# A change to a kernel

A Trainium2 kernel in raw Bass. Each change is traced through the code before it is run; then its result is given, and at the end why.

## The inputs

From the reference program:

~~~python
D_MODEL = 1024
BATCH = 1
SEQ = 256
DEPTH = 2
GRID_W = 64
CTX_LEN = 256
D_MIX = D_MODEL
GROUP_W = D_MIX // 4
GLA_HEADS = 4
GLA_DV = GROUP_W // GLA_HEADS
GLA_DK = GLA_DV // 2
GLA_QK_W = GLA_HEADS * GLA_DK
GLA_GATE_RANK = 16
GLA_GATE_NORM = 16.0
GLA_CHUNK = 64
CONF_WIDTH = 31
SC_WIDTH = 3
POOL_WINDOWS = (2, 4, 8, 16)
POOL_GROUPS = 4
POOL_GW = GROUP_W // POOL_GROUPS
N_GROUPS = 4
EXPERTS_PER_GROUP = 8
N_EXPERTS = N_GROUPS * EXPERTS_PER_GROUP
TOP_K_INNER = 2
D_EXPERT = D_MODEL // 2
MOE_BLOCK = 256
NORM_EPS = 1e-6
IN_SPLITS = (GLA_QK_W, GLA_QK_W, GROUP_W, GROUP_W, GLA_GATE_RANK, GLA_GATE_RANK,
             2 * GROUP_W, GROUP_W, GROUP_W, GROUP_W, GROUP_W)
N_IN = 2 * GLA_QK_W + 2 * GLA_GATE_RANK + 8 * GROUP_W
kernel_name = 'hybrid_parallel_group_flow_block'
_drawn_inputs = setup_inputs
def setup_inputs(seed: int = 0) -> dict:
    key = jax.random.key(seed)
    keys = iter(jax.random.split(key, 32))
    def rnd(shape, scale):
        return jax.random.normal(next(keys), shape, jnp.float32) * scale
    L, D = DEPTH, D_MODEL
    return {
        'x': rnd((BATCH, SEQ, D), 1.0),
        'c': rnd((BATCH, D), 1.0),
        'ctx': rnd((BATCH, CTX_LEN, D), 1.0),
        'c_ctx': rnd((D,), 1.0),
        'w_mod': rnd((L, D, 6 * D), 0.5 * D ** -0.5),
        'b_mod': rnd((L, 6 * D), 0.02),
        'g_norm1': 1.0 + rnd((L, D), 0.05),
        'g_norm2': 1.0 + rnd((L, D), 0.05),
        'w_in': rnd((L, D, N_IN), D ** -0.5),
        'gla_w_gate_f': rnd((L, GLA_GATE_RANK, GLA_QK_W), GLA_GATE_RANK ** -0.5),
        'gla_b_gate_f': rnd((L, GLA_QK_W), 0.1),
        'gla_w_gate_b': rnd((L, GLA_GATE_RANK, GLA_QK_W), GLA_GATE_RANK ** -0.5),
        'gla_b_gate_b': rnd((L, GLA_QK_W), 0.1),
        'gla_g_out': 1.0 + rnd((L, GROUP_W), 0.05),
        'conf_w_dw': rnd((L, CONF_WIDTH, GROUP_W), CONF_WIDTH ** -0.5),
        'conf_b_dw': rnd((L, GROUP_W), 0.02),
        'conf_ln_g': 1.0 + rnd((L, GROUP_W), 0.05),
        'conf_ln_b': rnd((L, GROUP_W), 0.02),
        'sc_w_dw': rnd((L, SC_WIDTH, GROUP_W), SC_WIDTH ** -0.5),
        'pool_w': rnd((L, POOL_GROUPS, POOL_GW, POOL_GW), POOL_GW ** -0.5),
        'pool_scale': 1.0 + rnd((L, GROUP_W), 0.1),
        'w_out': rnd((L, D_MIX, D), D_MIX ** -0.5),
        'router_w_group': rnd((L, D, N_GROUPS), D ** -0.5),
        'router_b_group': rnd((L, N_GROUPS), 0.01),
        'router_w_expert': rnd((L, D, N_EXPERTS), D ** -0.5),
        'router_b_expert': rnd((L, N_EXPERTS), 0.01),
        'expert_w_in': rnd((L, N_EXPERTS, D, 2 * D_EXPERT), D ** -0.5),
        'expert_w_out': rnd((L, N_EXPERTS, D_EXPERT, D), D_EXPERT ** -0.5),
        'g_final': 1.0 + rnd((D,), 0.05),
    }
def setup_inputs(seed=0):
    import zlib
    import numpy as np
    out = dict(_drawn_inputs(seed))
    spreads = {}
    factors = {'c_ctx': 2.983,
     'gla_w_gate_f': 2.752,
     'gla_b_gate_f': 5.475,
     'gla_w_gate_b': 3.403,
     'gla_b_gate_b': 8.0,
     'gla_g_out': 5.184,
     'conf_b_dw': 5.134,
     'conf_ln_g': 5.796,
     'conf_ln_b': 21.34,
     'router_b_group': 14.404,
     'router_b_expert': 21.91,
     'pool_scale': 3.177}
    for name, (base, spread) in spreads.items():
        noise = np.random.default_rng([zlib.crc32(name.encode()), seed]).standard_normal(out[name].shape)
        drawn = base * np.exp(spread * noise) if base else spread * noise
        out[name] = jnp.asarray(drawn.astype(out[name].dtype))
    for name, factor in factors.items():
        out[name] = (out[name] * factor).astype(out[name].dtype)
    return out
~~~

## The kernel

This version passes the check below. Parts that the changes do not touch are left out, as marked.

~~~python
import numpy as np
from contextlib import ExitStack
import concourse.bass as bass
from concourse import mybir
ALU = mybir.AluOpType
ACT = mybir.ActivationFunctionType
F32 = mybir.dt.float32
BF16 = mybir.dt.bfloat16
I32 = mybir.dt.int32
U32 = mybir.dt.uint32
AX_X = mybir.AxisListType.X
P = 128
D = 1024
KT = D // P
DEPTH = 2
SEQ = 256
CTX = 256
XT_TILES = SEQ // P
TILES = (SEQ + CTX) // P
# ... lines 20 to 36 left out
NE = NG * EPG
# ... lines 38 to 40 left out
BLK = 32
QTR = D // 4
MAX_BLOCKS = 64
# ... lines 44 to 54 left out
def layer_tiles(l):
    return XT_TILES if l == DEPTH - 1 else TILES
CONST_COLS = {}
def _const_layout():
# ... lines 59 to 65 stand in the diff
        at += n
    return at
CONST_N = _const_layout()
INV = CONST_COLS["inv"][0]
TAIL = CONST_COLS["cum_f"][0]
TAIL_N = 2 * D
def constants():
    c = np.zeros((P, CONST_N), np.float32)
    def put(name, v):
        a, n = CONST_COLS[name]
        c[:, a:a + n] = v
# ... lines 77 to 93 left out
    put("rev32", NE - np.arange(NE)[None, :])
    thr = np.tile(BLK * np.arange(16.0), (P, 2, 1))
    thr[:, 0, 0] = -1.0
# ... lines 97 to 102 stand in the diff
    shift = np.zeros((P, DEPTH, NE + 1), np.float32)
    for l in range(DEPTH):
        moved = np.full(NE, min(e for e in range(NE) if e not in FIXED[l]), np.float32)
        for n, (e, at) in enumerate(FIXED[l].items()):
# ... lines 107 to 116 left out
    for g, win in enumerate(WINDOWS):
        parts = slice(64 * (g % 2), 64 * (g % 2) + 64)
# ... lines 119 to 124 left out
    nt = layer_tiles(l)
# ... lines 126 to 152 left out
    jobs = []
# ... lines 154 to 156 left out
        elif name in ("modT", "nextT"):
# ... lines 158 to 160 left out
        elif name in ("rms", "modu"):
# ... lines 162 to 167 left out
def psum_jobs(l, opened=False):
    nt = layer_tiles(l)
    jobs = []
# ... lines 171 to 193 left out
    jobs += scan_jobs(l, opened)
    more = l + 1 < DEPTH
# ... lines 196 to 202 stand in the diff
           ("lists",): 2,           ("tables",): 3}
class PsumJobs:
# ... lines 205 to 207 left out
        self.at = {k: i for i, k in enumerate(self.keys)}
# ... lines 209 to 217 left out
        self.next = 0
    def lay_out(self, order):
        held = {b: -1 for b in range(8)}
        for key in order:
            i = self.at[key]
            b = BANK_OF.get(key[1:], min(held, key=held.get))
            self.where[key], self.last[key] = b, held[b]
# ... lines 225 to 231 stand in the diff
        self.where[key] = (slot, self.count[slot])
def stream(l):
# ... lines 234 to 241 left out
def stream_slots(l):
    slots = [3, 0, 2, 1, 3, 1, 2, 3, 0] if l == 0 else [0, 1, 2, 3, 0]
# ... lines 244 to 259 stand in the diff
    ctx = ExitStack()
    with ctx:
        def sb(name, shape, dt=F32):
            return ctx.enter_context(nc.sbuf_tensor(name, shape, dt))
        def sem(name):
            return ctx.enter_context(nc.semaphore(name))
        SLOT = 4 * D
        ring = sb("ring", [P, 6 * SLOT])
        X = sb("resid", [P, TILES, D])
        gates = sb("gates", [P, 2, D])
        actT = sb("actT", [P, KT * TILES * P])
        work = sb("work", [P, 6144])
        states = sb("states", [P, SLOT])
# ... lines 273 to 281 left out
        cst = sb("cst", [P, TAIL + TAIL_N])
# ... lines 283 to 294 left out
        gtab = sb("gtab", [P, MAX_BLOCKS + 4], I32)
# ... lines 296 to 300 left out
        banks = ctx.enter_context(nc.psum_tensor("bank", [P, 8, 512], F32))
        PS = [banks[:, i, :] for i in range(8)]
        hd = nc.dram_tensor("h_rows", [4 * TILES * P, QTR], F32, kind="Internal").ap()
        gd = nc.dram_tensor("gate_rows", [2 * 2 * DEPTH, D], F32, kind="Internal").ap()
        def const(name, parts=P):
            a, n = CONST_COLS[name]
            return cst[0:parts, a:a + n]
        def cut(t, a, n, dt=None):
            v = t[:, a:a + n]
            return v if dt is None else v.bitcast(dt)
        def bc(ap, axis, n):
            v = ap.unsqueeze(axis)
            shape = list(v.shape)
            shape[axis] = n
            return v.broadcast_to(shape)
        ident = const("ident")
        ones = const("ones")
        slot = [ring[:, s * SLOT:(s + 1) * SLOT] for s in range(6)] + [states[:, :], work[:, 6144 - SLOT:], actT[:, :],
# ... lines 319 to 327 stand in the diff
            return [slot[s][:, D * k:D * (k + 1)] for k in range(4)]
        aT = actT[:, :].rearrange("p (k t) -> p k t", k=KT)
# ... lines 330 to 341 left out
        qbd = scb
        S = states[:, :].rearrange("p (i c n) -> p i c n", i=2, c=NCH)
# ... lines 344 to 352 stand in the diff
        raw = msb[:, 0:256]
        xeT = msb[:, 256:512].rearrange("p (i n) -> p i n", i=2)
# ... lines 355 to 363 left out
        sm = Small()
# ... lines 365 to 368 left out
        warm = sm(1)
        dec = sm(2 * NCH).rearrange("p (i c) -> p i c", i=2)
        mt = sm(2 * KT).rearrange("p (v k) -> p v k", v=2)
# ... lines 372 to 378 stand in the diff
        blk = sm(2 * TILES).rearrange("p (j t) -> p j t", j=2)
        place = sm(2 * TILES).rearrange("p (j t) -> p j t", j=2)
        l32 = [work[:, 2048 + 128 * i:2176 + 128 * i].rearrange("p (t n) -> p t n", t=TILES) for i in range(6)]
# ... lines 382 to 391 left out
        mine = [lgT[:, 256 * j:256 * (j + 1)].rearrange("p (t s) -> p t s", t=TILES) for j in range(2)]
        first = work[:, 2048:2304].rearrange("p (t s) -> p t s", t=TILES)
        inblk = work[:, 3584:4096].rearrange("p (n b) -> p n b", b=MAX_BLOCKS)
# ... lines 395 to 401 stand in the diff
        s_in = [sem("x_loaded"), sem("ctx_loaded")]
        s_mpar = [sem(f"modulation_params_loaded{l}") for l in range(DEPTH)]
# ... lines 404 to 411 left out
        s_dve, s_act, s_pool = sem("vector_step"), sem("scalar_step"), sem("pool_step")
# ... lines 413 to 419 left out
        s_xn = sem("normed")
# ... lines 421 to 435 left out
        s_hd = sem("h_rows_stored")
# ... lines 437 to 443 left out
        s_tab = sem("gather_table_ready")
        s_iota = sem("iota_loaded")
        b_names = ("indices", "staged", "transposed", "tokens_ready", "hidden", "hidden_sb", "hidden_T", "silu",
# ... lines 447 to 452 stand in the diff
        s_mark = sem("pool_goes_on")
        s_paced = sem("stream_goes_on")
# ... lines 455 to 458 left out
        jobs = PsumJobs([j for l in range(DEPTH) for j in psum_jobs(l)])
        jobs.lay_out([k for l in range(DEPTH) for k, _ in psum_jobs(l, opened=True)])
# ... lines 461 to 469 left out
        def take(eng, l, *key):
            i = jobs.at[(l,) + key]
            eng.wait_ge(made, i + 1)
            return PS[jobs.where[(l,) + key]]
        def done(ins, who, l, *key):
            i = jobs.at[(l,) + key]
            jobs.taken[who].append(i)
            assert jobs.taken[who] == sorted(jobs.taken[who]) and jobs.upto[i][who] == len(jobs.taken[who]), key
            return ins.then_inc(read_a if who == "A" else read_d, 1)
        def got(eng, who, l, *key):
            eng.wait_ge(read_a if who == "A" else read_d, jobs.upto[jobs.at[(l,) + key]][who])
# ... lines 481 to 487 left out
        def norm_base(l, n):
            return sum(TILES + LAYER_T[i] for i in range(l)) + TILES * n
# ... lines 490 to 505 left out
        def state_in(d, c):
            n = ORDER[d].index(c)
# ... lines 508 to 513 stand in the diff
            logit = take(dve, l, "routerT")[:, 0:nt * (NE + NG)].rearrange("p (t n) -> p t n", t=nt)
            lg, le = logit[:, :, NE:], logit[:, :, 0:NE]
# ... lines 516 to 530 left out
            for top, (v, oh) in enumerate(((v1, oh1), (v2, oh2))):
# ... lines 532 to 535 left out
                link(tt(oh, t2, bc(cm, 2, NE), ALU.is_equal))
                if top == 0:
                    link(stt(lm, oh, -4.0 * BIG, lm, ALU.mult, ALU.add))
# ... lines 539 to 545 stand in the diff
            ins = ts(cnt[0:NE, 0:16], thr, bank[0:NE, 0:1], None, ALU.is_lt)
            done(ins, "D", l, "cnt")
# ... lines 548 to 551 left out
            ts(key_rows, const("ident", NE)[:, 0:NE], order_key[0:NE, :], None, ALU.mult).then_inc(s_key, 1)
# ... lines 553 to 562 left out
            ts(slots_ahead, place_of[:, 0:NE], place_of[:, NE:NE + 1], float(BLK), ALU.is_gt, ALU.mult).then_inc(s_nb, 1)
# ... lines 564 to 570 left out
            link(red(pos[:, 1, 0:nt], t2, ALU.add))
            at, bk, sl = [z[:, :, 0:nt] for z in (pos, blk, place)]
            for j in range(2):
# ... lines 574 to 579 stand in the diff
            ts(at_place, const("block", NE)[:, 0:PLACES], ahead_of[0:NE, 0:1], cnt[0:NE, 0:1], ALU.is_equal,
               ALU.mult).then_inc(s_onl, 1)
            link(ts(bk, at, 1.0 / BLK, -0.484375, ALU.mult, ALU.add))
# ... lines 583 to 607 left out
            if more:
                done(dve.tensor_copy(xtab[0:1, 0:3 * PLACES + 1], bank[0:1, 0:3 * PLACES + 1]), "D", l, "lists")
                got(dve, "D", l, "lists")
                dve.sem_inc(s_xt, 1)
            else:
                done(dve.tensor_copy(xrow[0:1, 0:3 * PLACES + 2], bank[0:1, 0:3 * PLACES + 2]), "D", l, "lists")
# ... lines 614 to 622 left out
                link(ts(row(turns), row(turns), WRITTEN_OUT // 3 + 1.0, None, ALU.max))
                tt(row(first_at), row(first_at), pad, ALU.add)
                link(stt(row(in_all), row(turns), 3.0, row(in_all), ALU.mult, ALU.add))
# ... lines 626 to 634 stand in the diff
            if l + 1 < DEPTH:
                for h in range(2):
                    quarter(l + 1, 2 + h, l, "nextT", 1, h)
        def blocks_before(eng, at):
            return eng.value_load(xtab[0:1, bass.ds(at, 1)], min_val=1, max_val=MAX_BLOCKS)
        def blocks_in_all(eng):
            return eng.value_load(xtab[0:1, 3 * PLACES:3 * PLACES + 1], min_val=ALWAYS, max_val=MAX_BLOCKS)
        def blocks_of(eng, at):
            n = eng.value_load(xtab[0:1, bass.ds(at + PLACES, 1)], min_val=1, max_val=SEQ * 2 // BLK)
            first = eng.value_load(xtab[0:1, bass.ds(at, 1)], min_val=0, max_val=MAX_BLOCKS)
# ... lines 645 to 649 left out
        def load_modulation(eng, l):
            b = t_in["b_mod"][l].rearrange("(i p k) -> p i k", p=P, k=KT)
            eng.dma_start(bmod[:, :, :], b).then_inc(s_mpar[l], 16)
            eng.dma_start(gnorm[:, :], t_in["g_norm2"][l].rearrange("(p k) -> p k", k=KT)).then_inc(s_mpar[l], 16)
        def load_params(eng, l):
            n = 0
            def ld(o, i):
                nonlocal n
                eng.dma_start(o, i).then_inc(s_par[l], 16)
                n += 1
            row = lambda name: t_in[name][l:l + 1, :]
            ld(vecs[0:CONF_K, :], t_in["conf_w_dw"][l])
            ld(vecs[V_CB:V_CB + 1, :], row("conf_b_dw"))
            ld(vecs[V_LG:V_LG + 1, :], row("conf_ln_g"))
            ld(vecs[V_LB:V_LB + 1, :], row("conf_ln_b"))
            ld(vecs[V_SC:V_SC + SC_K, :], t_in["sc_w_dw"][l])
            ld(vecs[V_PS:V_PS + 1, :], row("pool_scale"))
            ld(wgate[0:RANK, 0:QK_W], t_in["gla_w_gate_f"][l])
            ld(wgate[RANK:2 * RANK, QK_W:2 * QK_W], t_in["gla_w_gate_b"][l])
            ld(wgate[2 * RANK:2 * RANK + 1, 0:QK_W], row("gla_b_gate_f"))
            ld(wgate[2 * RANK:2 * RANK + 1, QK_W:2 * QK_W], row("gla_b_gate_b"))
            ld(gout[:, :], row("gla_g_out").broadcast_to([P, GROUP_W]))
            for g in range(4):
                h = 64 * (g % 2)
                ld(poolw[h:h + 64, g // 2, h:h + 64], t_in["pool_w"][l, g])
            ld(wrt[:, :, 0:NE], t_in["router_w_expert"][l].rearrange("(p k) n -> p k n", k=KT))
            ld(wrt[:, :, NE:], t_in["router_w_group"][l].rearrange("(p k) n -> p k n", k=KT))
            for g in (0, 64):
                ld(rbias[g:g + NE, :], t_in["router_b_expert"][l:l + 1, :].rearrange("o n -> n o"))
                ld(rbias[g + NE:g + NE + NG, :], t_in["router_b_group"][l:l + 1, :].rearrange("o n -> n o"))
            assert n == N_PAR, n
        xg_clear = []
        block = ctx.enter_context(nc.Block())
        @block.sync
        def _(sp):
            sp.dma_start(craw[:, 0, :], t_in["c"][0].rearrange("(p k) -> p k", k=KT)).then_inc(s_c, 16)
            sp.dma_start(craw[:, 1, :], t_in["c_ctx"].rearrange("(p k) -> p k", k=KT)).then_inc(s_c, 16)
            sp.dma_start(X[:, 0:XT_TILES, :], t_in["x"][0].rearrange("(t p) d -> p t d", p=P)).then_inc(s_in[0], 16)
            sp.dma_start(X[:, XT_TILES:, :], t_in["ctx"][0].rearrange("(t p) d -> p t d", p=P)).then_inc(s_in[1], 16)
            for l in range(DEPTH):
                def half_chunk(s, h):
                    e, c = [k for k, v in HELD[l].items() if v == s][0]
                    if c == 2:
                        src = ewout[e + NE * l:e + NE * l + 1, :, 2 * h:2 * h + 2, :].rearrange("o p k n -> (o p) k n")
                    else:
                        src = ewin[e + NE * l:e + NE * l + 1, c, :, 2 * D * h:2 * D * (h + 1)]
                        src = src.rearrange("o p (k n) -> (o p) k n", k=2)
                    sp.dma_start(halves(s)[h], src).then_inc(slot_ready[s], 16)
                for local, key in enumerate(stream(l)):
                    s, _ = chunks.where[key]
                    n = key[2]
                    if local >= (2 if l else 6):
                        sp.wait_ge(slot_ready[chunks.where[stream(l)[local - 2]][0]],
                                   chunks.where[stream(l)[local - 2]][1])
                    if local >= 4:
                        before = max(i for i in range(local) if stream_slots(l)[i] == s)
                        sp.wait_ge(made, jobs.at[last_use(stream(l)[before])] + 1)
                    elif l:
# ... lines 708 to 710 left out
                        if s == 2:
                            sp.wait_ge(b_out[l - 1], of_29 + 0)
                        else:
                            sp.wait_ge(b_hid[l - 1], (of_29 if s < 2 else of_30) + 0)
                        sp.sem_inc(s_paced, 1)
                    dst = slot_view(key)
                    if key[1] == "mod" and n < 4:
                        src = wmod[key[0]][:, :, 0:2 * D].rearrange("p k (i q c) -> p k i q c", i=2, q=4)[:, :, :, n, :]
                        dst = dst.rearrange("p k (i c) -> p k i c", i=2)
# ... lines 720 to 725 left out
                    if key == (0, "win", 0):
                        first_win = dst, src
                        dst, src = dst[:, 0:4, :], src[:, 0:4, :]
                    sp.dma_start(dst, src).then_inc(slot_ready[s], 16)
                    if key == (l, "win", 3):
                        if l:
                            sp.wait_ge(made, jobs.at[(l, "vec")] + 1)
# ... lines 733 to 741 stand in the diff
                def expert_chunk(e, c, s):
                    if c == 2:
                        src = ewout[bass.ds(e + NE * l, 1), :, :, :].rearrange("o p k n -> (o p) k n")
                        dst = slot[s].rearrange("p (k n) -> p k n", k=4)
                    else:
                        src = ewin[bass.ds(e + NE * l, 1), c, :, :].rearrange("o p n -> (o p) n")
                        dst = slot[s]
                    sp.dma_start(dst, src).then_inc(slot_ready[s], 16)
# ... lines 750 to 756 stand in the diff
                    if s == 5 or key == (l, "wout", 0):
# ... lines 758 to 764 stand in the diff
                    elif s == 6:
# ... lines 766 to 783 stand in the diff
                            continue
                        sp.wait_ge((b_scA, b_hid, b_out)[c][l], gone + 0)
                        sp.sem_inc(s_paced, 1)
                        expert_chunk(e, c, chunk_slot(l, j, c))
                sp.wait_ge(s_xt, l + 1)
                if l + 1 < DEPTH:
                    with sp.Fori(1, NE // 3) as turn:
                        for j in range(3):
                            refill(turn * 3 + j, j)
                    for e in range(NE // 3 * 3, NE):
                        refill(e, e)
                else:
                    for e in range(ALWAYS, WRITTEN_OUT):
                        refill(e, e)
                    with sp.Fori(WRITTEN_OUT // 3, turns_in_all(sp)) as turn:
                        for j in range(3):
                            refill(turn * 3 + j, WRITTEN_OUT + j)
                    sp.dma_start(gfin, t_in["g_final"].rearrange("(o d) -> o d", o=1).broadcast_to([P, D])).then_inc(s_gf, 16)
            for t in range(XT_TILES):
                sp.wait_ge(s_fin, t + 1)
                sp.dma_start(out[0, t * P:(t + 1) * P, :], X[:, t, :]).then_inc(s_out, 16)
            sp.wait_ge(s_out, 16 * XT_TILES)
        @block.gpsimd
        def _(pool):
            steps = [0]
            def link(ins):
                steps[0] += 1
                ins.then_inc(s_pool, 1)
                pool.wait_ge(s_pool, steps[0])
# ... lines 813 to 816 left out
            for l in range(DEPTH):
# ... lines 818 to 825 left out
                def load_gates():
                    pool.wait_ge(s_gs, 16 * (2 * l + 1))
                    row = 4 * l
                    pool.dma_start(gates[:, 0:vs, :], bc(gd[row:row + vs, :], 0, P)).then_inc(s_gb, 16)
                def load_expert_gates():
                    pool.wait_ge(s_gs, 16 * (2 * l + 2))
                    row = 4 * l + 2
                    for g in range(4):
                        pool.dma_start(egate[BLK * g:BLK * (g + 1), 0:vs, :],
                                       bc(gd[row:row + vs, QTR * g:QTR * (g + 1)], 0, BLK)).then_inc(s_eg5, 16)
# ... lines 836 to 839 left out
                if l == 0:
                    s, landed = chunks.where[(0, "mod", 1)]
                    pool.wait_ge(slot_ready[s], landed)
                    pool.wait_ge(s_setup, 6)
                    load_params(pool, 0)
                    pool.dma_start(cst[:, INV:CONST_N], t_in["consts"][:, INV:]).then_inc(s_inv, 16)
                n = POOL_N if nt == TILES else POOL_X
                for m in range(2):
# ... lines 848 to 866 left out
                    pool.sem_inc(s_pdiff, 1)
# ... lines 868 to 880 left out
                        store_gates(5)
                        load_expert_gates()
# ... lines 883 to 888 stand in the diff
                pool.memset(ye[0], 0.0).then_inc(s_pool, 1)
                steps[0] += 1
                pool.memset(sel, 0.0).then_inc(b_sel[l], 1)
                pool.sem_inc(b_t1[l], 1)
                pool.wait_ge(s_res, sum(LAYER_T[:l + 1]))
                pool.wait_ge(s_pool, steps[0])
                rows_h = hd[0:4 * nt * P, :]
                def gather(b, k):
                    pool.tensor_copy(gidx[:, b:b + 1], gtab[:, bass.ds(k, 1)]).then_inc(b_idx[l], 1)
                    pool.wait_ge(b_idx[l], k - 1)
                    pool.sem_inc(s_mark, 1)
# ... lines 900 to 903 left out
                def stage(b, k):
                    pool.wait_ge(b_t1[l], k + 1)
                    pool.sem_inc(s_mark, 1)
                    pool.tensor_copy(xs, xg[:, b, :]).then_inc(b_xs[l], 1)
                    pool.wait_ge(b_xs[l], k + 1)
                    pool.sem_inc(s_mark, 1)
                for b in range(2):
# ... lines 911 to 918 stand in the diff
                for b in range(2):
                    gather(b, b + 2)
                pool.wait_ge(s_xt, l + 1)
                count = blocks_in_all(pool)
# ... lines 923 to 926 left out
                        stage(b, i * 2 + b)
                        gather(b, i * 2 + b + 2)
# ... lines 929 to 937 stand in the diff
            def link(ins):
                steps[0] += 1
                ins.then_inc(s_act, 1)
                act.wait_ge(s_act, steps[0])
            def copy(o, i, func=ACT.Copy, **kw):
                return act.activation(o, i, func, **kw)
            act.dma_start(cst[:, 0:INV], t_in["consts"][:, 0:INV]).then_inc(s_cst, 16)
# ... lines 945 to 964 left out
            def root_of_squares(l, n, t):
                if n == 1:
                    act.wait_ge(s_res, sum(LAYER_T[:l]) + t + 1)
                elif l and t < LAYER_T[l - 1]:
                    act.wait_ge(s_comb, sum(LAYER_T[:l - 1]) + t + 1)
                    act.wait_ge(s_gend, l)
                scratch = xn[:, t, :] if n else work[:, 4096 + 1024 * (t % 2):5120 + 1024 * (t % 2)]
                link(act.activation(scratch, X[:, t, :], ACT.Square, accum_out=ss[:, t:t + 1]))
                copy(rstd[:, t:t + 1], ss[:, t:t + 1], ACT.Sqrt, bias=const("eps"), scale=1.0 / D).then_inc(s_ss, 1)
            def norm(l, tiles):
                for t in range(tiles):
                    if l == 0 and t % XT_TILES == 0:
                        act.wait_ge(s_in[t // XT_TILES], 16)
                    root_of_squares(l, 0, t)
            def second_norm(l, t):
                root_of_squares(l, 1, t)
                act.wait_ge(s_rstd, norm_base(l, 1) + t + 1)
                act.activation(xn[:, t, :], X[:, t, :], ACT.Copy, scale=rstd[:, t:t + 1]).then_inc(s_xn, 1)
# ... lines 983 to 1001 left out
            for l in range(DEPTH):
# ... lines 1003 to 1095 left out
                def squares(t):
# ... lines 1097 to 1103 left out
                    copy(so, so, ACT.Sqrt, bias=const("eps"), scale=1.0 / DV).then_inc(s_ro, 1)
# ... lines 1105 to 1118 left out
                               bias=rbias[rows, :])
                done(ins, "A", l, "router")
# ... lines 1121 to 1144 stand in the diff
                    gate_T = PS[2][:, 0:256].rearrange("p (i n) -> p i n", i=2)[:, :, 0:2 * BLK]
                    copy(sil, gate_T, ACT.Silu).then_inc(b_sil[l], 1)
# ... lines 1147 to 1149 left out
        def _(pe):
            mm = pe.matmul
# ... lines 1152 to 1166 left out
            def chunk(l, *key):
                s, v = chunks.where[(l,) + key]
                pe.wait_ge(slot_ready[s], v)
# ... lines 1170 to 1189 left out
            def norm_T(l):
                for t in range(TILES):
                    pe.wait_ge(s_xn, norm_base(l, 0) + t + 1)
# ... lines 1193 to 1201 left out
            def half_T(l, half):
                per = LAYER_T[l] // 2
                for i in range(per):
                    t = per * half + i
                    pe.wait_ge(s_xn, norm_base(l, 1) + t + 1)
# ... lines 1207 to 1227 left out
            for l in range(DEPTH):
# ... lines 1229 to 1487 left out
                mm(bank[0:NE, 0:NE], const("ones", NE)[:, 0:NE], key_rows, start=True, stop=True).then_inc(made, 1)
# ... lines 1489 to 1491 left out
                mm(bank[0:NE, NE:NE + 1], sooner, const("ones", NE)[:, 0:1], start=True, stop=True).then_inc(made, 1)
# ... lines 1493 to 1498 left out
                mm(bank[:, 0:nt * NE].rearrange("p (t e) -> p t e", t=nt), nbrep[0:NE, :],
                   bc(slots_ahead, 1, nt), start=False, stop=True, skip_group_check=True).then_inc(made, 1)
# ... lines 1501 to 1504 left out
                if l + 1 < DEPTH:
# ... lines 1506 to 1512 stand in the diff
                            ins = mm(bank[BLK * g:BLK * (g + 1), 0:QTR], first[:, t, BLK * b:BLK * (b + 1)],
                                     htok[:, t, QTR * g:QTR * (g + 1)], start=t == 0, stop=t == nt - 1)
# ... lines 1515 to 1517 left out
                def tokens_T():
                    for i in range(2):
                        ins = tr(PS[0][:, i * P:(i + 1) * P], xs[:, i * P:(i + 1) * P], ident)
                    ins.then_inc(b_t1[l], 1)
# ... lines 1522 to 1524 left out
                pe.wait_ge(b_xs[l], 1)
# ... lines 1526 to 1534 left out
                bank = open_(l, "tables")
                for i in range(2 * nt):
# ... lines 1537 to 1543 stand in the diff
                def hidden(h, s):
                    w = fourths(s)
# ... lines 1546 to 1572 left out
                whole = nt == XT_TILES
                if whole:
                    pe.wait_ge(b_ye[l], 1)
                    pe.wait_ge(b_sel[l], 1)
                    scatter(0, True)
                pe.wait_ge(s_xt, l + 1)
                def expert(e, j, landed):
                    s0, s1, s2 = [chunk_slot(l, j, c) for c in range(3)]
                    n, first = blocks_of(pe, e)
                    with pe.Fori(0, n) as b:
                        k = first + b
                        pe.wait_ge(b_xeT[l], k + 1)
                        pe.wait_ge(slot_ready[s0], landed[0])
                        hidden(0, s0)
                        pe.wait_ge(b_ye[l], k + 1)
                        pe.wait_ge(b_sel[l], k + 1)
# ... lines 1589 to 1594 stand in the diff
                        tokens_T()
                        pe.wait_ge(b_raw[l], k + 1)
# ... lines 1597 to 1601 left out
                        pe.wait_ge(slot_ready[s2], landed[2])
# ... lines 1603 to 1618 left out
                count = blocks_in_all(pe)
                pe.wait_ge(b_ye[l], count + 1)
                pe.wait_ge(b_sel[l], count + 1)
                if whole:
                    scatter(0, False).then_inc(b_scA[l], 1)
                else:
                    pe.wait_ge(b_evB[l], count + 1)
                    scatter(0, True).then_inc(b_scA[l], 1)
                    pe.wait_ge(b_xeT[l], count + 1)
                    scatter(2, True, 0).then_inc(b_scB[l], 1)
                    pe.wait_ge(s_comb, sum(LAYER_T[:l + 1]))
                pe.wait_ge(b_xeT[l], count + 1)
        @block.vector
        def _(dve):
# ... lines 1633 to 1637 left out
            def link(ins):
                dve.wait_ge(s_dve, step(ins))
            tt = dve.tensor_tensor
            ts = dve.tensor_scalar
            stt = dve.scalar_tensor_tensor
            def invert_rms(l, n, t):
                dve.wait_ge(s_ss, norm_base(l, n) + t + 1)
# ... lines 1645 to 1670 left out
                    done(dve.tensor_reduce(mt[:, :, 4 * h:4 * h + 4], rows, AX_X, ALU.add), "D", l, "modT", i, h)
# ... lines 1672 to 1739 left out
            for l in range(DEPTH):
# ... lines 1741 to 1860 left out
                dve.sem_inc(s_S, 1)
# ... lines 1862 to 1896 left out
                for name, *args in gla_steps(l):
                    if name in stages:
# ... lines 1899 to 1905 stand in the diff
                def turn(k):
                    if not whole:
# ... lines 1908 to 1913 left out
                    dve.wait_ge((b_scA if whole else b_scB)[l], k + 1)
                    ts(sel[:, 0:N], iota[:, 0:N], tabt[:, bass.ds(k, 1)], tabw[:, bass.ds(k, 1)], ALU.is_equal,
                       ALU.mult).then_inc(b_sel[l], 1)
                    if not whole:
                        added(1, b_evB[l])
                    dve.wait_ge(b_out[l], k + 1)
# ... lines 1920 to 1925 stand in the diff
                dve.wait_ge(s_eg5, 16 * 4 * (l + 1))
                dve.sem_inc(b_evB[l], 1)
                count = blocks_in_all(dve)
                with dve.Fori(0, count) as k:
                    turn(k)
                dve.wait_ge(b_scA[l], count + 1)
                for t in range(nt):
                    if t == XT_TILES:
                        dve.wait_ge(b_scB[l], count + 1)
# ... lines 1935 to 1940 left out
            dve.wait_ge(s_rstd, norm_base(DEPTH, 0) + XT_TILES)
            dve.wait_ge(s_gf, 16)
            for t in range(XT_TILES):
                stt(X[:, t, :], X[:, t, :], rstd[:, t:t + 1], gfin, ALU.mult, ALU.mult).then_inc(s_fin, 1)
# ... lines 1945 to 1965 left out
~~~

## The check

Each version is built for the chip and then run in the instruction-level simulator with its race detector on. The run must end, and the outputs must be finite and agree with the reference within bounds. A version can fail by a data race, a semaphore race, a deadlock, NaN or inf, wrong values, a read of memory that it has not written, or a refusal by the build. The simulator fills memory that was never written with NaN and refuses most reads of bytes that still belong to an earlier tile.

## Change 1, to the kernel above

~~~diff
--- before.py
+++ after.py
@@ -59,7 +59,7 @@
     at = 0
     for name, n in (("ident", P), ("ones", P), ("before", P), ("sel", 2), ("heads", HEADS), ("pair", 2), ("eps", 1), ("chunks", 2),
                     ("tok1", TILES), ("qrow", 1), ("rev4", NG), ("rev32", NE), ("thr", 2 * 16), ("expert", 1),
-                    ("slot", P), ("block", MAX_BLOCKS), ("key", DEPTH),
+                    ("slot", P), ("block", MAX_BLOCKS), ("rows_ahead", MAX_BLOCKS), ("key", DEPTH),
                     ("shift", DEPTH * (NE + 1)), ("cum_f", P), ("cum_b", P), ("after", P), ("prev", P),
                     ("inv", 2 * POOL_N)):
         CONST_COLS[name] = (at, n)
@@ -97,6 +97,7 @@
     thr[0:ALWAYS, 1, 0] = -1.0
     put("thr", thr.reshape(P, 32))
     put("expert", j)
+    put("rows_ahead", BLK * np.arange(2, MAX_BLOCKS + 2)[None, :])
     put("slot", i % BLK)
     put("block", np.arange(MAX_BLOCKS)[None, :])
     key = np.tile(np.arange(P, dtype=np.float32)[:, None], (1, DEPTH))
@@ -196,7 +197,7 @@
     jobs += [(("router",), "A")] * opened + [(("next", 2), "A")] * more + half_jobs(1) + [(("router",), "A")] * (not opened)
     jobs += [(("routerT",), "D")] + [(("htok", t, h), "A") for t in range(nt) for h in range(2)]
     jobs += [(("cnt",), "D"), (("order",), "D"), (("rank",), "D"), (("pos",), "D"), (("blocks",), "D")]
-    jobs += [(("next", 3), "A")] * more + [(("first", 0), ""), (("first", 1), "")]
+    jobs += [(("next", 3), "A")] * more + [(("first", 0), "")] + [(("first", 1), "")] * more
     jobs += [(k, "") for k, _ in turned_jobs("nextT", 1)] * more + [(("lists",), "D"), (("tables",), "D")]
     return [((l,) + k, c) for k, c in jobs]
 BANK_OF = {("blocks",): 1, ("next", 3): 2, ("first", 0): 4, ("first", 1): 5, ("nextT", 1, 0): 6, ("nextT", 1, 1): 7,
@@ -225,7 +226,7 @@
             held[b] = i
 class Ring:
     def __init__(self):
-        self.count = [0] * 12
+        self.count = [0] * 11
         self.where = {}
     def add(self, key, slot):
         self.count[slot] += 32 if slot >= 10 else 16
@@ -244,16 +245,16 @@
     slots += ([1, 2, 3, 1, 2, 1, 2] if l == 0 else [1, 2, 1, 3, 2, 1, 3])
     return slots + ([1, 0, 2] + [0, 2, 0, 2] if l + 1 < DEPTH else [1, 0, 3])
 GROUPS = [(0, 1, 2), (3, 4, 5), (8, 6, 7)]
-HELD = [{(NE - 1, 0): 9}, {(3, 0): 9, (3, 1): 10, (3, 2): 11}]
+HELD = [{(NE - 1, 0): 9}, {(3, 0): 9, (3, 1): 10}]
 ALWAYS = 4
-WRITTEN_OUT = 9
+WRITTEN_OUT = 6
 SPREAD = 13
 FIXED = [{0: 0, 1: 1, 2: 2, NE - 1: NE - 1}, {e: e for e in range(ALWAYS)}]
 RANKED = [NE - len(f) for f in FIXED]
 def chunk_slot(l, e, c):
     if (e, c) in HELD[l]:
         return HELD[l][(e, c)]
-    return expert_slot(e - (l == DEPTH - 1 and e > ALWAYS - 1), c)
+    return expert_slot(e, c)
 def expert_slot(e, c):
     return GROUPS[(e + 1) % 3][c]
 def build(nc, t_in, out):
@@ -319,9 +320,7 @@
                                                                  held[:, :]]
         def halves(s):
             parts = arena[:, 0:2 * D].rearrange("p (k n) -> p k n", k=2)
-            if s == 11:
-                return [parts, cst[:, TAIL:TAIL + TAIL_N].rearrange("p (k n) -> p k n", k=2)]
-            return [X[:, 2:4, :], gates[:, :, :]]
+            return [gates[:, :, :], parts]
         def fourths(s):
             if s >= 10:
                 return [h[:, k, :] for h in halves(s) for k in range(2)]
@@ -344,9 +343,11 @@
         pin = states[:, 0:2 * POOL_N].rearrange("p (m n) -> p m n", m=2)
         pA = states[:, 2 * POOL_N:3 * POOL_N]
         pB = states[:, 3 * POOL_N:4 * POOL_N]
-        htok = states[:, 0:4096].rearrange("p (t d) -> p t d", t=TILES)
+        htoks = [states[:, 0:4096].rearrange("p (t d) -> p t d", t=TILES), X[:, XT_TILES:, :]]
         xg = work[:, 0:512].rearrange("p (b n) -> p b n", b=2)
         xs = work[:, 512:768]
+        picks = work[:, 0:BLK * XT_TILES].rearrange("p (t s) -> p t s", t=XT_TILES)
+        picked = work[:, 256:256 + 2 * BLK * XT_TILES].rearrange("p (j t s) -> p j t s", j=2, t=XT_TILES)
         iota = work[:, 768:1280]
         ye = [work[:, 1280:1536], msb[:, 768:1024]]
         sel = work[:, 1536:2048]
@@ -372,7 +373,7 @@
         r4 = [sm(TILES * NG).rearrange("p (t n) -> p t n", t=TILES) for _ in range(4)]
         rr = [sm(TILES) for _ in range(8)]
         wt = sm(2 * TILES).rearrange("p (j t) -> p j t", j=2)
-        pos = sm(2 * TILES).rearrange("p (j t) -> p j t", j=2)
+        pos_all = sm(2 * TILES)
         cnt = sm(17)
         ahead_of = sm(2)
         order_key = sm(1)
@@ -395,7 +396,7 @@
         oneh = work[:, 4096:5120].rearrange("p (n s) -> p n s", s=P)
         rows2 = work[:, 5120:6144].rearrange("p (n w b) -> p n w b", w=2, b=MAX_BLOCKS)
         made, read_a, read_d = sem("made"), sem("read_a"), sem("read_d")
-        slot_ready = [sem(f"slot_ready{s}") for s in range(10)] + [sem("slot_in_parts_ready"), sem("second_slot_in_parts_ready")]
+        slot_ready = [sem(f"slot_ready{s}") for s in range(10)] + [sem("slot_in_parts_ready")]
         s_c = sem("conditions_loaded")
         s_cst = sem("constants_loaded")
         s_inv = sem("window_counts_loaded")
@@ -447,6 +448,7 @@
                    "act_ready", "out", "out_sb", "scatter_ready", "scattered", "scattered2", "added", "added2")
         b_idx, b_xs, b_t1, b_xeT, b_hid, b_raw, b_t2, b_sil, b_hT, b_out, b_ye, b_sel, b_scA, b_scB, b_evA, b_evB = [
             [sem(f"b_{n}{l}") for l in range(DEPTH)] for n in b_names]
+        b_pick, b_picks, b_g = [[sem(f"b_{n}{l}") for l in range(DEPTH)] for n in ("pick_terms", "picks", "rows_picked")]
         b_gath = [[sem(f"b_gathered{l}_{b}") for b in range(2)] for l in range(DEPTH)]
         s_xg = sem("s_first_blocks_on_chip")
         s_gend = sem("gathers_over")
@@ -508,6 +510,7 @@
             return S[:, d, ORDER[d][n - 1], :] if n else S0
         def route(dve, link, tt, ts, stt, quarter, first_tokens, l, nt):
             N = nt * P
+            pos = pos_all[:, 0:2 * nt].rearrange("p (j t) -> p j t", j=2)
             red = lambda o, i, op: dve.tensor_reduce(o, i, AX_X, op)
             small_t = lambda z: z[:, 0:nt]
             big_t = lambda z: z[:, 0:nt, :]
@@ -539,7 +542,8 @@
             tt(M, oh1, oh2, ALU.add).then_inc(s_M, 1)
             ins = tt(dv, v2, v1, ALU.subtract)
             ins.then_inc(s_ddh, 1)
-            dve.memset(gtab[:, MAX_BLOCKS:], 4000000)
+            if l + 1 < DEPTH:
+                dve.memset(gtab[:, MAX_BLOCKS:], 4000000)
             bank = take(dve, l, "cnt")
             more = l + 1 < DEPTH
             thr = const("thr", NE)[:, 0:16] if more else const("thr", NE)[:, 16:32]
@@ -574,6 +578,8 @@
                 ins = tt(mine[j][:, 0:nt, :], bc(const("block"), 1, nt), bc(pos[:, j, 0:nt], 2, MAX_BLOCKS), ALU.is_equal)
             link(ins)
             tt(first[:, 0:nt, :], mine[0][:, 0:nt, :], mine[1][:, 0:nt, :], ALU.add).then_inc(s_first, 1)
+            if not more:
+                tt(picks, mine[0][:, 0:nt, BLK:2 * BLK], mine[1][:, 0:nt, BLK:2 * BLK], ALU.add).then_inc(b_picks[l], 1)
             bank = take(dve, l, "blocks")
             done(ts(ahead_of[0:NE, :], bank[0:NE, 0:2], 1.0 / BLK, None, ALU.mult), "D", l, "blocks")
             got(dve, "D", l, "blocks")
@@ -626,9 +632,10 @@
                 dve.tensor_copy(xtab[0:1, :], xrow[0:1, 0:3 * PLACES + 2]).then_inc(s_xt, 1)
             f0, f1 = tabf
             bank = take(dve, l, "tables")
-            link(ts(f1, bank[:, 0:MAX_BLOCKS], 0.0, 4.0e6, ALU.is_equal, ALU.mult))
-            link(stt(f0, bank[:, 0:MAX_BLOCKS], 4.0, f1, ALU.mult, ALU.add))
-            ts(gtab[:, 0:MAX_BLOCKS], f0, const("qrow"), None, ALU.add).then_inc(s_tab, 1)
+            if more:
+                link(ts(f1, bank[:, 0:MAX_BLOCKS], 0.0, 4.0e6, ALU.is_equal, ALU.mult))
+                link(stt(f0, bank[:, 0:MAX_BLOCKS], 4.0, f1, ALU.mult, ALU.add))
+                ts(gtab[:, 0:MAX_BLOCKS], f0, const("qrow"), None, ALU.add).then_inc(s_tab, 1)
             ts(tabt[:, :], bank[:, 0:MAX_BLOCKS], -1.0, None, ALU.add)
             ins = dve.tensor_copy(tabw[:, :], bank[:, MAX_BLOCKS:2 * MAX_BLOCKS])
             done(ins, "D", l, "tables")
@@ -733,9 +740,6 @@
                         e, c = [k for k, v in HELD[l].items() if v == 9][0]
                         held_src = ewin[e + NE * l:e + NE * l + 1, c, :, :].rearrange("o p n -> (o p) n")
                         sp.dma_start(held[:, :], held_src).then_inc(slot_ready[9], 16)
-                        if l:
-                            sp.wait_ge(s_xn, norm_base(l, 0) + TILES)
-                            half_chunk(10, 0)
                     if key == (0, "mod", 1):
                         dst, src = first_win
                         sp.dma_start(dst[:, 4:, :], src[:, 4:, :]).then_inc(s_win0, 16)
@@ -750,7 +754,7 @@
                 if l + 1 < DEPTH:
                     ahead = (0, 1), (0, 0), (0, 2), (2, 1), (2, 0), (1, 0), (2, 2), (1, 1), (1, 2)
                 else:
-                    ahead = (0, 0), (2, 0), (0, 1), (0, 2), (2, 1), (2, 2), (1, 0), (1, 1), (1, 2)
+                    ahead = (0, 0), (2, 0), (0, 1), (1, 1), (0, 2), (2, 2), (2, 1), (1, 0), (1, 2)
                 for e, c in ahead:
                     s = expert_slot(e, c)
                     key = [k for k in stream(l) if chunks.where[k][0] == s][-1] if s < 4 else None
@@ -758,7 +762,7 @@
                         sp.wait_ge(s_pre, l + 1)
                     elif s < 4:
                         sp.wait_ge(made, jobs.at[last_use(key)] + 1)
-                    elif s == 4:
+                    elif s == 4 or s == 6 and l + 1 == DEPTH:
                         sp.wait_ge(made, jobs.at[(l, "o", LAYER_T[l] - 1)] + 1)
                     elif s == 8:
                         sp.wait_ge(made, jobs.at[(l, "htok", LAYER_T[l] - 1, 1)] + 1)
@@ -766,18 +770,15 @@
                         sp.wait_ge(s_hd, 16 * sum(LAYER_T[:l + 1]))
                         sp.wait_ge(made, jobs.at[(l, "first", 1)] + 1)
                     else:
-                        sp.wait_ge(made, jobs.at[(l, "tables")] + 1)
-                        sp.wait_ge(s_tab, l + 1)
+                        got(sp, "D", l, "tables")
                     expert_chunk(e, c, s)
                     if l + 1 == DEPTH and s == 8:
                         sp.wait_ge(s_res, sum(LAYER_T))
-                        half_chunk(10, 1)
+                        half_chunk(10, 0)
                 if l + 1 == DEPTH:
-                    half_chunk(11, 0)
-                    half_chunk(11, 1)
+                    half_chunk(10, 1)
                 def refill(at, j):
-                    late = l + 1 == DEPTH and isinstance(at, int) and at < ALWAYS + 3
-                    gone = blocks_before(sp, at - 3 if late else at - 2)
+                    gone = blocks_before(sp, at - 2)
                     e = at if isinstance(at, int) and at in FIXED[l] else expert_at(sp, at)
                     for c in range(3):
                         if isinstance(at, int) and (at, c) in HELD[l]:
@@ -883,6 +884,11 @@
                 pool.wait_ge(made, jobs.at[(l, "routerT")] + 1)
                 pool.iota(iota, pattern=[[1, 512]], base=0, channel_multiplier=0,
                           allow_small_or_imprecise_dtypes=True).then_inc(s_iota, 1)
+                if l + 1 == DEPTH:
+                    pool.memset(ye[0], 0.0).then_inc(b_ye[l], 1)
+                    pool.memset(sel, 0.0).then_inc(b_sel[l], 1)
+                    pool.sem_inc(s_gend, 1)
+                    continue
                 pool.memset(xg[:, :, :], 0.0).then_inc(s_pool, 1)
                 steps[0] += 1
                 xg_clear.append(steps[0])
@@ -911,8 +917,7 @@
                     pool.wait_ge(s_xg, 2 * l + b + 1)
                     stage(b, b)
                     if b == 0:
-                        if l + 1 < DEPTH:
-                            pool.wait_ge(made, jobs.at[(l, "nextT", 1, 1)] + 1)
+                        pool.wait_ge(made, jobs.at[(l, "nextT", 1, 1)] + 1)
                         pool.memset(ye[1], 0.0).then_inc(b_ye[l], 1)
                 pool.wait_ge(s_tab, l + 1)
                 pool.wait_ge(s_hd, 16 * sum(LAYER_T[:l + 1]))
@@ -929,9 +934,9 @@
                 for b in range(2):
                     pool.wait_ge(b_gath[l][b], turns * 16)
                 pool.sem_inc(s_gend, 1)
-                if l + 1 < DEPTH:
-                    load_modulation(pool, l + 1)
-                    load_params(pool, l + 1)
+                got(pool, "D", l, "routerT")
+                load_modulation(pool, l + 1)
+                load_params(pool, l + 1)
         @block.scalar
         def _(act):
             steps = [0]
@@ -1121,24 +1126,32 @@
                 for t in range(nt):
                     for h in range(2):
                         bank = take(act, l, "htok", t, h)
-                        done(copy(htok[:, t, 512 * h:512 * (h + 1)], bank[:, :]), "A", l, "htok", t, h)
+                        done(copy(htoks[l][:, t, 512 * h:512 * (h + 1)], bank[:, :]), "A", l, "htok", t, h)
+                    if l + 1 == DEPTH:
+                        continue
                     got(act, "A", l, "htok", t, 1)
                     dst = hd[4 * P * t:4 * P * (t + 1), :].rearrange("(p h) n -> p (h n)", h=4)
-                    act.dma_start(dst, htok[:, t, :]).then_inc(s_hd, 16)
+                    act.dma_start(dst, htoks[l][:, t, :]).then_inc(s_hd, 16)
                 act.wait_ge(s_ddh, 2 * l + 1)
                 copy(r4[1][:, 0:nt, :], r4[0][:, 0:nt, :], ACT.Exp).then_inc(s_eg, 1)
                 act.wait_ge(s_ddh, 2 * l + 2)
                 copy(rr[3][:, 0:nt], rr[2][:, 0:nt], ACT.Exp).then_inc(s_eg, 1)
                 if l + 1 < DEPTH:
                     quarter_rows(l, 3, "next")
-                act.wait_ge(s_pool, xg_clear[l])
-                for b in range(2):
-                    bank = take(act, l, "first", b)
-                    copy(xg[:, b, :], bank[:, 0:QTR]).then_inc(s_xg, 1)
+                if l + 1 < DEPTH:
+                    act.wait_ge(s_pool, xg_clear[l])
+                    for b in range(2):
+                        bank = take(act, l, "first", b)
+                        copy(xg[:, b, :], bank[:, 0:QTR]).then_inc(s_xg, 1)
+                else:
+                    copy(xs, take(act, l, "first", 0)[:, 0:QTR]).then_inc(b_xs[l], 1)
                 act.wait_ge(s_xt, l + 1)
                 count = blocks_in_all(act)
                 act.activation(warm, const("eps"), ACT.Silu)
                 with act.Fori(0, count) as k:
+                    if l + 1 == DEPTH:
+                        act.wait_ge(b_g[l], k + 1)
+                        copy(xs, PS[3][:, QTR:2 * QTR]).then_inc(b_xs[l], 1)
                     act.wait_ge(b_hid[l], k + 1)
                     copy(raw, PS[1][:, 0:256]).then_inc(b_raw[l], 1)
                     act.wait_ge(b_t2[l], k + 1)
@@ -1506,7 +1519,8 @@
                     mod_product(l, 3, "next")
                 got(pe, "A", l, "htok", nt - 1, 1)
                 pe.wait_ge(s_first, l + 1)
-                for b in range(2):
+                htok = htoks[l]
+                for b in range(2 if l + 1 < DEPTH else 1):
                     bank = open_(l, "first", b)
                     for t in range(nt):
                         for g in range(4):
@@ -1537,7 +1551,8 @@
                     ins = mm(bank[:, 0:P], oneh[:, i, :], rows2[:, i, :, :].rearrange("p w b -> p (w b)"), start=i == 0,
                              stop=i == 2 * nt - 1)
                 ins.then_inc(made, 1)
-                pe.wait_ge(s_xg, 2 * l + 2)
+                if l + 1 < DEPTH:
+                    pe.wait_ge(s_xg, 2)
                 for c, s in (("A", read_a), ("D", read_d)):
                     pe.wait_ge(s, jobs.upto[jobs.next - 2][c])
                     freed[c] = jobs.upto[jobs.next - 2][c]
@@ -1589,6 +1604,15 @@
                         if not whole:
                             pe.wait_ge(b_evB[l], k + 1)
                         scatter(0, not whole).then_inc(b_scA[l], 1)
+                        if whole:
+                            got(pe, "D", l, "tables")
+                            pe.wait_ge(b_picks[l], k + 1)
+                            for t in range(nt):
+                                for g in range(4):
+                                    q = slice(BLK * g, BLK * (g + 1))
+                                    ins = mm(PS[3][q, QTR:2 * QTR], picks[:, t, :], htok[:, t, QTR * g:QTR * (g + 1)],
+                                             start=t == 0, stop=t == nt - 1)
+                            ins.then_inc(b_g[l], 1)
                         pe.wait_ge(slot_ready[s1], landed[1])
                         hidden(1, s1).then_inc(b_hid[l], 1)
                         pe.wait_ge(b_xs[l], k + 2)
@@ -1899,7 +1923,7 @@
                         stages[name](*args)
                 modulate_half(l, 1)
                 def tokens(k):
-                    dve.wait_ge(b_t1[l], k + 2)
+                    dve.wait_ge(b_t1[l], k + 2 if l + 1 < DEPTH else k + 1)
                     dve.tensor_copy(xeT, PS[0][:, 0:256].rearrange("p (i n) -> p i n", i=2)).then_inc(b_xeT[l], 1)
                 route(dve, link, tt, ts, stt, quarter, lambda: tokens(0), l, nt)
                 whole = nt == XT_TILES
@@ -1920,6 +1944,11 @@
                     for v in range(vs):
                         ins = tt(ye[v], PS[3][:, 0:QTR], egate[:, v, :], ALU.mult)
                     ins.then_inc(b_ye[l], 1)
+                    if whole:
+                        stt(picked.rearrange("p j t s -> p (j t) s"), bc(const("slot")[:, 0:BLK], 1, 2 * nt), const("rows_ahead")[:, bass.ds(k, 1)],
+                            bc(pos_all[:, 0:2 * nt], 2, BLK), ALU.add, ALU.is_equal).then_inc(b_pick[l], 1)
+                        dve.wait_ge(b_pick[l], k + 1)
+                        tt(picks, picked[:, 0, :, :], picked[:, 1, :, :], ALU.add).then_inc(b_picks[l], 1)
                 dve.wait_ge(s_xt, l + 1)
                 got(dve, "D", l, "tables")
                 dve.wait_ge(s_iota, l + 1)
~~~

### Trace

1. The diff, hunk by hunk.
- `rows_ahead` (64 columns) joins the constants, holding `BLK*(2..65)`.
- Job `("first", 1)` now exists only for layer 0.
- The ring counts 11 slots.
- `HELD[1]` loses `(3, 2): 11`, `WRITTEN_OUT` goes from 9 to 6, and `chunk_slot` loses its shift by one.
- `halves` becomes gates then arena. Slot 11 and its semaphore go.
- `htoks`, `picks`, `picked`, `pos_all` and `b_pick`, `b_picks`, `b_g` are new.
- `route` skips the gather table in layer 1 and writes `picks`.
- SP changes its preload order, its waits for slots 6 and 7, its half chunks, and the `late` rule in `refill`.
- Pool leaves layer 1 early.
- ACT copies `xs` from `first` and then from PS[3]. PE computes the next block's rows into PS[3].
- DVE waits for `b_t1` at k+1 in layer 1 and builds `picks` each turn.

2. Constants. `CONST_COLS` is laid out by name, and the new entry stands before `cum_f`, so `TAIL` moves with it. The array `cst` grows by 64 fp32 columns, 256 bytes. Removing slot 11 takes away the use of the tail as a load target. This closes.

3. Do the picks name the right rows? Before the loop, `mine[..][BLK:2*BLK]` gives positions 32 to 63, which is block 1. PE trip 0 waits for `b_picks` >= 1 and computes block 1. DVE turn 0 then compares `slot + 64` with `pos`, giving block 2, and trip 1 waits for 2. For a middle k=5, the constant is 32*7=224, which is block 7, used in trip 6. The two columns j cover `pos_all[0:4]`, and `pos` in layer 1 views the same four columns as (2, 2). `picked` takes 128 columns at 256 and `picks` takes 64 at 0, so both stay clear of `xs` at 512. `stt` and `tt` have SBUF operands, legal on VectorE. The values close.

4. Can DVE overwrite `picks` while PE reads it? DVE does so after its turn's wait `b_out[l] >= k+1`. PE issues the row products before the out product of that trip, and the Trainium skill's TensorE page says that MATMULs complete in program order. This closes.

5. PS[3] carries the out result in columns 0 to 255 and the rows in 256 to 511. Does PE write the bank while another engine reads it? In trip k PE first waits for `b_ye >= k+1`. The memset gives 1 and turn k-1 gives k+1, after DVE has read PS[3]. ACT copies after `b_g >= k+1`, and PE waits for `b_xs >= k+2` before `tokens_T` and the out product. The count: `first` gives 1 and the copy in trip k gives k+2. The out result closes before the next start flag in that bank. No conflict.

6. `b_t1` lost Pool's increment. PE's `tokens_T` before the loop makes 1, and `tokens(0)` now waits for 1. After trip 0 it is 2, wanted by `tokens(1)`. This closes.

7. `htoks[1]` is `X[:, 2:4]`. Context rows are read by ACT's own norm at the start of layer 1, and `half_chunk(10, 0)` no longer writes there. Slot 6 in layer 1 takes the branch for `("o", 1)`, so the missing key `("first", 1)` is not looked up. Gates are loaded after `s_res`, arena after the last preload. Slot 7 waits for `read_d` of tables, which follows the last PE read of `oneh` and `rows2` and DVE's read of `mine`. These close.

8. `s_gend` still gets one increment per layer. `load_params` for layer 1 runs in layer 0 after `routerT` was read. This closes.

9. Which load serves every chunk of layer 1? The preload list covers experts 0, 1 and 2: slots 3, 4, 5, then 8, 6, 7, then 0, 1, 2. Expert 3: chunk 0 is held in slot 9 and chunk 1 in slot 10. Chunk 2 is no longer in `HELD[1]`, so `chunk_slot(1, 3, 2)` gives `expert_slot(3, 2)` = `GROUPS[1][2]` = 5.
Who loads slot 5 with expert 3? The only refills in the layer-1 branch are `for e in range(ALWAYS, WRITTEN_OUT): refill(e, e)`, which is e = 4 and 5, and the Fori from turn 2, which is experts 6 and up. `ALWAYS` is still 4. Nothing calls `refill(3, 3)`. Layer 0 starts at turn 1, hence at expert 3, so it is complete. In the version before, all three chunks of expert 3 were held, so starting at 4 was right.

10. Could another line load it? `half_chunk` is called only for slot 10 now. `expert_chunk` is called from the preload list and from `refill`. So in layer 1 slot 5 receives expert 0's chunk 2, and next expert 6's chunk 2.

11. What happens at PE? `expert(3, ...)` always has at least one block, as `blocks_of` has a minimum of 1. It waits for `slot_ready[5] >= landed[2]` before the out product. The lines that compute `landed` are left out. If they count the slot's second use, the needed value is one load above expert 0's. The next load of slot 5 is `refill(6)`, whose `blocks_before(4)` requires `b_out` for the blocks through expert 3. Expert 3's out product is itself held by the wait. SP then waits for PE and PE for SP. If they count only issued loads, PE would use expert 0's output matrix for expert 3 and produce wrong values.

12. Before that point, steps 3 to 8 found no race. Refills of 4 and 5 go to slots 8, 6, 7 and 0, 1, 2 after experts 1 and 2, so they are consistent with a rotation in which 3 belongs to slot 5. A landed count that follows the same rotation per slot gives expert 3 the second load.

13. Weighing: the missing load of expert 3's third chunk is certain on every schedule. The waits are written per slot and use, so the likely form is PE waiting on slot 5 for an increment that SP can issue only after PE goes on. Wrong values are the alternative if the count was tied to issued loads. The forecast is a deadlock in layer 1 at expert 3.

Verdict before the run: it deadlocks (chance of passing: 7 in 100).

### Result

The version deadlocked.

~~~text
DeadlockException: Deadlock detected!
simulate(): machine quiescent with 44 timeline(s) still parked — deadlock:
  core 0 I-1488: parked on SemWait { wait: SyncWait { sync_type: semaphore, id: 205, ant_name: Some("b_rows_picked1"), wait_mode: sem_ge_reg, wait_value: None, wait_reg: Some("Activation_tmp_1485") }, receive_overhead_ns: 8 }
  core 0 I-4352: parked on SemWait { wait: SyncWait { sync_type: semaphore, id: 108, ant_name: Some("slot_ready5"), wait_mode: sem_ge_imm, wait_value: Some(208), wait_reg: None }, receive_overhead_ns: 29 }
[cut]
~~~

## Trying a fix

Steps 9 to 11 found this fault. The wait for 208 on `slot_ready5` is likely PE's at expert 3: 11 loads in layer 0 and expert 0's give 192. The message is cut. `refill(3, 3)` supplies the missing load; its `HELD` test skips chunks 0 and 1.

~~~diff
--- before.py
+++ after.py
@@ -795,5 +795,5 @@
                         refill(e, e)
                 else:
-                    for e in range(ALWAYS, WRITTEN_OUT):
+                    for e in range(ALWAYS - 1, WRITTEN_OUT):
                         refill(e, e)
                     with sp.Fori(WRITTEN_OUT // 3, turns_in_all(sp)) as turn:
~~~

The refill of expert 3 waits for `b_out` through expert 0, the last reader of slot 5, and its load brings `slot_ready5` to 208. That wait needs nothing from expert 3, so no cycle is left. Later loads of slot 5 then keep the rotation: expert 6 brings 224. The risk is a fault the deadlock hid, in the left-out `landed` counts of the loop or in the new `picks` hand-over, which only now runs to its end. Chance of passing: 82 in 100.

The patched version passed the check.

The pass confirms that the missing load of expert 3's third chunk was the fault; the patched version was not run on a chip. The patch cures it and gives up nothing of the change. SP now takes expert 3's refill before those of experts 4 and 5. That 208 is PE's wait at expert 3 is a reading of the left-out `landed` lines that agrees with the pass; the 224 that expert 6 brings is a count of the printed loads of slot 5. A separate call of `refill(3, 3)` before the loop would serve as well.

## Why change 1 failed

The rule that decides the case is that every chunk a wait counts needs a load that can be issued before that wait is passed. It comes from the code. Before the change `(3, 2): 11` in `HELD[1]` protected these lines, so refills could start at `ALWAYS`. A chip would hang too (not run): the Trainium skill's page on debugging hangs names an unsatisfiable set of semaphore waits as a cause.

The trace in hindsight. The forecast was right. Step 9 decided it, by finding no refill of expert 3, and step 11 gave the cycle between SP and PE; both hold. Steps 11 and 12 rested on the left-out lines that compute `landed`, and steps 11 and 13 kept wrong values as the alternative. The deadlock rules that alternative out, and the awaited count agrees with a rotation by slot. Step 6 placed the `tokens_T` before the loop partly on left-out lines. No second fault was named. The patched version passes with the picks, the PS[3] halves and the context rows unchanged, so the check found nothing against steps 3 to 8.

To carry over. When a change removes a pinned buffer and sends its chunk back to a rotating slot, list every chunk of every expert against the line that loads it, and check that the first refill index moved with the pin.
